# A change to a kernel

A Trainium2 kernel in raw Bass. Each change is traced through the code before it is run; then its result is given, and at the end why.

## The inputs

From the reference program:

~~~python
D_MODEL = 1024
BATCH = 1
SEQ = 512
DEPTH = 2
DEC_BATCH = 1
DEC_SEQ = 32
PAST_LEN = 128
CHUNK = 64
N_EVEN = (DEPTH + 1) // 2
N_ODD = DEPTH // 2
ALPHA = (2 * DEPTH) ** 0.25
BETA = (8 * DEPTH) ** -0.25
LN_EPS = 1e-5
D_MIX = D_MODEL
GLA_HEADS = 4
GLA_DV = D_MIX // 2 // GLA_HEADS
GLA_DK = GLA_DV // 2
GLA_GATE_RANK = 16
GLA_GATE_TAU = 16.0
POOL_GROUPS = 4
POOL_WIDTH = D_MIX // 2
POOL_CH = POOL_WIDTH // POOL_GROUPS
POOL_WINDOWS = (2, 4, 8, 16)
POOL_HIST = 15
D_IN_EVEN = 2 * GLA_HEADS * GLA_DK + 2 * GLA_HEADS * GLA_DV + GLA_GATE_RANK + POOL_WIDTH
MLA_HEADS = 8
MLA_NOPE = 64
MLA_ROPE = 32
MLA_V = 64
MLA_Q_RANK = 256
MLA_KV_RANK = 128
ROPE_THETA = 10000.0
ATTN_Q_BLOCK = 128
MLA_SCALE = (MLA_NOPE + MLA_ROPE) ** -0.5
GMLP_GROUPS = 4
GMLP_WIDTH = D_MIX - MLA_HEADS * MLA_V
GMLP_CH = GMLP_WIDTH // GMLP_GROUPS
GMLP_CHUNK = 128
D_IN_ODD = MLA_Q_RANK + MLA_KV_RANK + MLA_ROPE + 2 * GMLP_WIDTH
N_GROUPS = 4
EXPERTS_PER_GROUP = 8
TOP_K = 2
~~~

The reference program's inputs, by name, type and shape:

~~~text
x_prompt: float32 [1, 512, 1024]
x_sample: float32 [1, 32, 1024]
state_gla: float32 [1, 1, 4, 64, 128]
state_pool: float32 [1, 1, 15, 512]
cache_mla_ckv: float32 [1, 1, 128, 128]
cache_mla_kpe: float32 [1, 1, 128, 32]
w_in_even: float32 [1, 1024, 2064]
w_gate_up: float32 [1, 16, 256]
b_gate: float32 [1, 256]
gla_norm_g: float32 [1, 128]
pool_w: float32 [1, 4, 128, 128]
pool_scale: float32 [1, 512]
w_out_even: float32 [1, 1024, 1024]
w_in_odd: float32 [1, 1024, 1440]
mla_q_norm_g: float32 [1, 256]
mla_w_uq: float32 [1, 256, 768]
mla_kv_norm_g: float32 [1, 128]
mla_w_uk: float32 [1, 128, 512]
mla_w_uv: float32 [1, 128, 512]
gmlp_norm_g: float32 [1, 512]
gmlp_norm_b: float32 [1, 512]
gmlp_ws: float32 [1, 4, 128, 128]
gmlp_bs: float32 [1, 4, 128]
w_out_odd: float32 [1, 1024, 1024]
ln_mix_g: float32 [2, 1024]
ln_mix_b: float32 [2, 1024]
router_group_w: float32 [2, 1024, 4]
router_group_b: float32 [2, 4]
router_expert_w: float32 [2, 1024, 32]
router_expert_b: float32 [2, 32]
expert_w1: float32 [2, 32, 1024, 256]
expert_w3: float32 [2, 32, 1024, 256]
expert_w2: float32 [2, 32, 256, 1024]
ln_ffn_g: float32 [2, 1024]
ln_ffn_b: float32 [2, 1024]
~~~

## The kernel

This version passes the check below. Parts that the changes do not touch are left out, as marked.

~~~python
import concourse.bass as bass
from concourse import mybir
from contextlib import ExitStack
import numpy as np
F32 = mybir.dt.float32
I32 = mybir.dt.int32
U32 = mybir.dt.uint32
ALU = mybir.AluOpType
ACT = mybir.ActivationFunctionType
AX = mybir.AxisListType
P = 128
DM = 1024
KT = DM // P
SEQ, DEC, PAST = 512, 32, 128
TOK = SEQ + DEC
ROWS = [128, 128, 128, 128, 32]
NT = len(ROWS)
DEPTH = 2
ALPHA = float((2 * DEPTH) ** 0.25)
EPS = 1e-5
NE, DE = 32, 256
NG, EPG = 4, 8
SLOTS = 64
OVER = 2 * TOK // SLOTS + 1
MAXB = NE + OVER
PAIRS, NPAIR = NE // 2, MAXB // 2
SLOT13, SLOT2 = 3, 4
PEELED = PAIRS - 1
# ... lines 29 to 32 left out
HALF = DM // 2
W13, W2 = 2 * KT * 2 * DE, 2 * 2 * DM
SBUF = 16512
MAP = {"ident": 0, "gates": 128, "x_tok": 144, "first": 5264, "second": 5264 + 4 * W13, "rest": 5264 + 4 * W13 + 2 * W2, "end": 53214}
TABLE, ROUTER, INDEX = 5744, 6312, 6640
# ... lines 38 to 41 left out
GH, GK, GV, GR = 4, 64, 128, 16
# ... lines 43 to 46 left out
def constant_table():
# ... lines 48 to 57 left out
    for layer, order in enumerate(ORDERS):
# ... lines 59 to 68 left out
        before = (i[:, None] - P) > (i[None, :] - w)
# ... lines 70 to 84 left out
    for g in ("all", "route", "even", "rope"):
        first = at
# ... lines 87 to 91 left out
class Constants:
    def __init__(self, span, S, group, name):
        first, width = S.places["group " + group]
# ... lines 95 to 99 left out
class Span:
    def __init__(self, nc, prefix, first, last):
        self.nc, self.prefix, self.at, self.last = nc, prefix, first, last
    def __call__(self, name, shape, dt=F32):
        size = -(-int(np.prod(shape[1:])) // 8) * 8
        assert self.at + size <= self.last, (name, self.at, size, self.last)
        tile = self.nc.alloc_sbuf_tensor_at(self.prefix + name, shape, dt, offset=SBUF + 4 * self.at)
        self.at += size
        return tile[:]
def rest(nc, prefix, first, last=None):
    return Span(nc, prefix, MAP["rest"] + first, MAP["end"] if last is None else MAP["rest"] + last)
class Stage(ExitStack):
    def __init__(self, nc, prefix):
        super().__init__()
        self.nc, self.prefix, self.sems = nc, prefix, []
    def sem(self, name):
        self.sems.append(self.nc.alloc_semaphore(self.prefix + "s_" + name))
        return self.sems[-1]
    def named(self, part):
        return lambda name: self.sem(part + name)
    def __exit__(self, *exc):
        out = super().__exit__(*exc)
        if exc[0] is None and self.sems:
            self.nc.clear_and_free_semaphores(self.sems)
            self.nc.all_engine_barrier()
        return out
class Chain:
    def __init__(self, sem):
        self.sem, self.n = sem, 0
    def inc(self, ins):
        ins.then_inc(self.sem, 1)
        self.n += 1
        return self.n
class Part:
    def __init__(self, sync, scalar, vector, gpsimd, tensor):
        self.sync, self.scalar, self.vector, self.gpsimd, self.tensor = sync, scalar, vector, gpsimd, tensor
# ... lines 136 to 138 left out
        self.S, self.layer = S, layer
# ... lines 140 to 145 left out
    def load13(self, sp, pair, experts=None):
# ... lines 147 to 150 left out
    def load2(self, sp, pair, experts=None):
# ... lines 152 to 155 left out
    for _ in range(times):
        T.matmul(bank[:, 0:P], ident, ident, start=True, stop=True)
class Logits:
    def __init__(self, nc, S, W, order, banks):
        self.nc, self.S, self.W, self.order, self.banks = nc, S, W, order, banks
        prefix = f"lg{W.layer}_"
        self.first, self.width = S.places["group route"]
# ... lines 163 to 165 left out
        self.wr, self.bias = small("wr", [P, KT, NG + NE]), small("bias", [P, NG + NE])
        self.loaded, self.tabled, self.turned, self.copied, self.ready = (W.sem("logits_" + x) for x in ("loaded", "tabled", "turned", "copied", "ready"))
    def load(self, sp):
        layer = self.W.layer
# ... lines 170 to 187 left out
                mm = self.nc.tensor.transpose(self.S.bank[self.banks[m % 4]][:, q * P:q * P + n], self.S.x_tok[0:n, t, k * P:(k + 1) * P], self.S.ident("ident")[0:n, 0:n])
# ... lines 189 to 200 left out
    def product(self, pe, i):
        n = ROWS[self.order[i]]
        if i == 0:
            pe.wait_ge(self.loaded, 32)
        pe.wait_ge(self.copied, 2 * i + 2)
        for k in range(KT):
            mm = self.nc.tensor.matmul(self.place(i, n), self.ring[:, i % 2, k, 0:n], self.wr[:, k, :], start=(k == 0), stop=(k == KT - 1))
        mm.then_inc(self.ready, 1)
# ... lines 209 to 211 left out
        for h, bank in enumerate((lower, upper)):
# ... lines 213 to 219 left out
def residual(V, lower, upper, t, x_tok, s):
    n = ROWS[t]
    parts = [(lower[0:n, :], HALF), (upper[0:n, :], HALF)] if t < 4 else [(lower[DEC * q:DEC * (q + 1), 0:256], 256) for q in range(4)]
    for i, (y, width) in enumerate(parts):
        cols = slice(i * width, (i + 1) * width)
        ins = V.scalar_tensor_tensor(s[0:n, cols], x_tok[0:n, t, cols], ALPHA, y, ALU.mult, ALU.add)
# ... lines 226 to 230 left out
    for _ in range(3):
# ... lines 232 to 237 left out
class RowNorm:
    def __init__(self, nc, sb, sem, name, ring, small=None):
        self.nc, self.ring = nc, ring
        self.g, self.b = sb(name + "_g", [P, DM]), sb(name + "_b", [P, DM])
        sb = small or sb
        self.st, self.mv, self.rstd = sb(name + "_st", [P, ring, 12]), sb(name + "_mv", [P, ring, 2]), sb(name + "_rstd", [P, ring])
        self.half, self.tmp = sb(name + "_half", [P, ring]), sb(name + "_tmp", [P, ring])
        self.done = sem(name + "_done")
        self.chain = Chain(sem(name + "_dve"))
    def link(self, dve, ins):
        dve.wait_ge(self.chain.sem, self.chain.inc(ins))
    def statistics(self, dve, i, n, src):
        V, r = self.nc.vector, i % self.ring
        for h in range(2):
            ins = V.bn_stats(self.st[0:n, r, 6 * h:6 * h + 6], src[0:n, h * HALF:(h + 1) * HALF])
        self.link(dve, ins)
        self.link(dve, V.bn_aggr(self.mv[0:n, r, :], self.st[0:n, r, :]))
        inverse_root(V, lambda ins: self.link(dve, ins), self.rstd[0:n, r:r + 1], self.half[0:n, r:r + 1], self.tmp[0:n, r:r + 1], self.mv[0:n, r, 1:2])
    def finish(self, dve, i, n, src, dst):
        V, r = self.nc.vector, i % self.ring
        self.link(dve, V.scalar_tensor_tensor(src[0:n, :], src[0:n, :], self.mv[0:n, r, 0:1], self.g[0:n, :], ALU.subtract, ALU.mult))
        V.scalar_tensor_tensor(dst[0:n, :], src[0:n, :], self.rstd[0:n, r:r + 1], self.b[0:n, :], ALU.mult, ALU.add).then_inc(self.done, 1)
# ... lines 260 to 262 left out
        for h, bank in enumerate((lower, upper)):
# ... lines 264 to 270 left out
def even_mixer(nc, S, W):
    bank, x_tok, ident = S.bank, S.x_tok, S.ident("ident")
# ... lines 273 to 281 left out
    R = W.logits = Logits(nc, S, W, ORDERS[0], [0, 1, 4, 5])
    sem, A = W.named("m0_"), MAP["first"]
    sb = Span(nc, "m0_", A, A + 2 * W13)
    w = [sb(f"w{c}", [P, KT, 512]) for c in range(4)]
    wo = Span(nc, "m0_", MAP["second"], MAP["rest"])("wo", [P, KT, DM])
    sb = rest(nc, "m0_", 6016)
# ... lines 288 to 291 left out
    sb = rest(nc, "m0_", 0)
# ... lines 293 to 297 left out
    C = Constants(sb, S, "even", "const")
    sb = Span(nc, "m0_", A + 2 * W13, A + 3 * W13)
# ... lines 300 to 314 left out
    sb = Span(nc, "m0_", A + 3 * W13, A + 4 * W13)
    xT = sb("xT", [P, KT, TOK])
    ln = RowNorm(nc, sb, sem, "mix", 2)
    W.mixed = ln.done
# ... lines 319 to 327 left out
    x_in, c_in, g_in, up_in, small, ln_in = [sem(f"x_in{i}") for i in range(3)], sem("c_in"), sem("g_in"), sem("up_in"), sem("small"), sem("ln_in")
# ... lines 329 to 336 left out
    dch, ach = Chain(sem("d_chain")), Chain(sem("a_chain"))
    D = S.d
    def sync(sp):
# ... lines 340 to 353 left out
        for j, dst in ((1, S.o["gla_state_sample"]), (4, S.o["gla_state_prompt"])):
            sp.wait_ge(d_st, CDONE[j + 1])
            src = state_s if j == 1 else state
# ... lines 357 to 373 left out
    def scalar(act):
        A = nc.scalar
        def alink(ins):
            act.wait_ge(ach.sem, ach.inc(ins))
# ... lines 378 to 402 left out
        ins = A.activation(la[0:DEC, 4, :], bank[5][0:DEC, 0:256], ACT.Abs)
# ... lines 404 to 410 left out
        def evacuate(j, c):
# ... lines 412 to 420 left out
            dst = (qk[0:n, j % 3, :], v[0:n, j % 3, :], r[0:n, j % 3, :], xp[0:n, j % 4, :])[c]
            src = bank[c % 2][0:n, :] if j != 1 else bank[0][DEC * c:DEC * (c + 1), :]
# ... lines 423 to 469 left out
    def vector(dve):
        V = nc.vector
        def link(ins):
            dve.wait_ge(dch.sem, dch.inc(ins))
# ... lines 474 to 500 left out
        for j, t in enumerate(ORDER):
            n = ROWS[t]
            nch, w_ = NCH[j], min(64, n)
            st = state if t < 4 else state_s
# ... lines 505 to 518 left out
            for h in range(2):
                hs = slice(64 * h, 64 * h + 64)
# ... lines 521 to 533 left out
            for c in range(nch):
                dve.wait_ge(p_sps, j + 1)
                dve.wait_ge(p_oc, CDONE[j] + c + 1)
                for m in range(2):
                    for h in range(2):
                        hs = slice(64 * h, 64 * h + 64)
# ... lines 540 to 545 left out
            for h in range(GH):
                hs = slice(h * GV, (h + 1) * GV)
# ... lines 548 to 552 left out
    def gpsimd(pool):
        for j, dst in ((1, S.o["pool_state_sample"]), (4, S.o["pool_state_prompt"])):
            n = ROWS[ORDER[j]]
            pool.wait_ge(in_sb, 4 * j + 4)
            pool.dma_start(dst[0, 0], xp[n - 15:n, j % 4, :]).then_inc(S.out_pool, 16)
        pool.wait_ge(S.out_pool, 32)
    def tensor(pe):
        T = nc.tensor
# ... lines 561 to 646 left out
        for j, t in enumerate(ORDER):
            n = ROWS[t]
            nch, w_ = NCH[j], min(64, n)
            st = state if t < 4 else state_s
# ... lines 651 to 693 left out
            for g, win in enumerate((2, 4, 8, 16)):
                now = C(f"first{win}" if t == 0 else f"window{win}")[0:n, 0:n]
                parts = [(xp[0:n, j % 4, g * P:(g + 1) * P], now)]
# ... lines 697 to 727 left out
def odd_mixer(nc, S, W):
    bank, x_tok, ident, D = S.bank, S.x_tok, S.ident("ident"), S.d
    KEYS = SEQ + PAST + DEC
    FIRST, FW = [0, AW, AW + MW], [AW, MW, MW]
    KPOS = [0, 128, 256, 384, SEQ + PAST]
    if True:
        front, late, back = (Span(nc, "m1_", MAP["first"] + i * W13, MAP["first"] + (i + 2) * W13) for i in (0, 2, 4))
        sb = late
# ... lines 736 to 740 left out
        with Stage(nc, "m1w_") as wc, ExitStack() as inner:
# ... lines 742 to 748 left out
            C = Constants(pb, S, "rope", "const")
            gates = S.gates
            yin = [val[:, 0:4, :].rearrange("p a n -> p (a n)").rearrange("p (k d) -> p k d", k=2), pb("y1", [P, 2, DM])[:]]
# ... lines 752 to 754 left out
            y_in = [sem("y_in0"), sem("y_in1")]
            ln_w, lnT_w = sem("ln_w"), sem("lnT_w")
# ... lines 757 to 790 left out
            dch, ach, gch = Chain(sem("d_chain")), Chain(sem("a_chain")), Chain(sem("g_chain"))
            block = pc.enter_context(nc.Block(no_gpsimd_drain=True))
            @block.sync
            def _(sp):
# ... lines 795 to 811 left out
                for t, n in enumerate(ROWS):
                    sp.wait_ge(d_n, t + 1)
                    sp.wait_ge(d_kpe, t + 1)
                    part = (lambda a: a[0, 0, t * P:t * P + n, :]) if t < 4 else (lambda a: a[0, 0])
                    which = "prompt" if t < 4 else "sample"
                    sp.dma_start(part(S.o["mla_ckv_" + which]), ckvn[0:n, t, :]).then_inc(S.out_done, 16)
                    sp.dma_start(part(S.o["mla_kpe_" + which]), kst[0:n, t, MN:QW]).then_inc(S.out_done, 16)
                sp.wait_ge(g_vn, NT)
                sp.dma_start(S.o["gmlp_v_sample"][0, 0], gv[0:DEC, (NT - 1) % 2, :]).then_inc(S.out_done, 16)
                sp.wait_ge(S.out_done, S.OUT_ODD)
            @block.scalar
            def _(act):
                A = nc.scalar
                def alink(ins):
                    act.wait_ge(ach.sem, ach.inc(ins))
                act.dma_start(fgT[:], D["ln_ffn_g"][0].rearrange("(k p) -> p k", p=P), allow_slow_non_contiguous=True).then_inc(lnT_w, 16)
                act.dma_start(fbT[:], D["ln_ffn_b"][0].rearrange("(k p) -> p k", p=P), allow_slow_non_contiguous=True).then_inc(lnT_w, 16)
                def turned_z(t):
# ... lines 830 to 833 left out
                    for k in range(KT):
                        ins = A.activation(xT[:, k, t * P:t * P + n], bank[4 + k // 4][:, (k % 4) * P:(k % 4) * P + n], ACT.Identity,
                                           bias=fbT[:, k:k + 1], scale=fgT[:, k:k + 1])
                    ins.then_inc(a_z, 1)
                def evacuate(t, c):
                    n, i = ROWS[t], 3 * t + c
                    act.wait_ge(p_in, i + 1)
                    src = bank[i % 2][0:n, 0:FW[c]] if t < 4 else bank[0][DEC * c:DEC * (c + 1), 0:FW[c]]
                    if c == 0:
# ... lines 843 to 845 left out
                        A.activation(lat[0:n, t % 2, :], src, ACT.Copy).then_inc(in_sb, 1)
                    elif c == 1:
                        A.activation(u[0:n, t, :], src, ACT.Gelu_apprx_tanh).then_inc(in_sb, 1)
                    else:
                        if t >= 2:
                            act.wait_ge(p_gate, t - 1)
                        A.activation(gv[0:n, t % 2, :], src, ACT.Gelu_apprx_tanh).then_inc(in_sb, 1)
# ... lines 853 to 866 left out
                def deviations(t):
                    n = ROWS[t]
                    act.wait_ge(d_ss, t + 1)
                    A.activation(rs[0:n, t % 2, :], ss[0:n, t % 2, :], ACT.Sqrt).then_inc(a_rs, 1)
                    act.wait_ge(d_vv, t + 1)
                    A.activation(vrs[0:n, :], vve[0:n, :], ACT.Sqrt).then_inc(a_vrs, 1)
# ... lines 873 to 878 left out
                for dst, src in ((qg, D["mla_q_norm_g"][0:1, :].to_broadcast([P, QR])), (kg, D["mla_kv_norm_g"][0:1, :].to_broadcast([P, P])),
# ... lines 880 to 882 left out
                    act.dma_start(dst[:], src).then_inc(small, 16)
# ... lines 884 to 888 left out
                for t, n in enumerate(ROWS):
# ... lines 890 to 899 left out
                    A.activation(ckvT[:, KPOS[t]:KPOS[t] + n], bank[3][:, 256:256 + n], ACT.Copy).then_inc(a_cqT, 1)
# ... lines 901 to 928 left out
            def _(dve):
                V = nc.vector
                def link(ins):
                    dve.wait_ge(dch.sem, dch.inc(ins))
                link(V.memset(kst[:], 0.0))
                dve.sem_inc(d_zero, 1)
                def summed(t):
                    n = ROWS[t]
                    src = x_tok[0:n, t, :]
                    dve.wait_ge(y_in[t % 2], 16 * (t // 2 + 1))
                    for k in range(2):
                        link(V.scalar_tensor_tensor(src, yin[t % 2][0:n, k, :], gates[0:n, ORDERS[0].index(t), k:k + 1], src, ALU.mult, ALU.add))
                    dve.sem_inc(d_sum, 1)
                    for h in range(2):
                        ins = V.bn_stats(fst[0:n, 6 * h:6 * h + 6], src[:, h * HALF:(h + 1) * HALF])
                    link(ins)
                    link(V.bn_aggr(fmv[0:n, :], fst[0:n, :]))
                    inverse_root(V, link, frs[0:n, :], fhalf[0:n, :], ftmp[0:n, :], fmv[0:n, 1:2])
                    V.tensor_scalar(src, src, fmv[0:n, 0:1], frs[0:n, :], ALU.subtract, ALU.mult).then_inc(d_z, 1)
# ... lines 948 to 954 left out
                dve.sem_inc(d_ws, 1)
# ... lines 956 to 959 left out
                def statistics(t):
                    n = ROWS[t]
                    dve.wait_ge(a_ss, t + 1)
                    V.tensor_scalar(ss[0:n, t % 2, 0:1], ss[0:n, t % 2, 0:1], 1.0 / QR, EPS, ALU.mult, ALU.add)
                    link(V.tensor_scalar(ss[0:n, t % 2, 1:2], ss[0:n, t % 2, 1:2], 1.0 / P, EPS, ALU.mult, ALU.add))
                    V.reciprocal(ss[0:n, t % 2, :], ss[0:n, t % 2, :]).then_inc(d_ss, 1)
                    dve.wait_ge(in_sb, 3 * t + 3)
                    link(V.bn_stats(vst[0:n, :], gv[0:n, t % 2, :]))
                    link(V.bn_aggr(vmv[0:n, :], vst[0:n, :]))
                    link(V.tensor_scalar(vve[0:n, :], vmv[0:n, 1:2], EPS, None, ALU.add))
                    V.reciprocal(vve[0:n, :], vve[0:n, :]).then_inc(d_vv, 1)
# ... lines 971 to 978 left out
                for t, n in enumerate(ROWS):
# ... lines 980 to 991 left out
                    V.tensor_scalar(gv[0:n, i, :], gv[0:n, i, :], vmv[0:n, 0:1], vrs[0:n, :], ALU.subtract, ALU.mult).then_inc(d_vs, 1)
# ... lines 993 to 998 left out
                    rotate((lo, hi), lo, hi, [qt[0:n, k, :, :] for k in range(4)], cos.unsqueeze(1).to_broadcast([n, MH, R2]),
                           sin.unsqueeze(1).to_broadcast([n, MH, R2])).then_inc(d_rope, 1)
# ... lines 1001 to 1012 left out
            def _(pool):
                G = nc.gpsimd
                G.memset(qT[QW:P, :, :], 0.0).then_inc(g_zero, 1)
                G.memset(kT[QW:P, :, :], 0.0).then_inc(g_zero, 1)
                pool.wait_ge(g_zero, 2)
                pool.wait_ge(small, 128)
                pool.wait_ge(ln_w, 32)
                def tokens(t):
                    n = ROWS[t]
                    pool.wait_ge(p_z, t + 1)
                    G.tensor_tensor(x_tok[0:n, t, :], x_tok[0:n, t, :], fg[0:n, :], ALU.mult).then_inc(g_gain, 1)
                    pool.wait_ge(g_gain, t + 1)
                    G.tensor_tensor(x_tok[0:n, t, :], x_tok[0:n, t, :], fb[0:n, :], ALU.add).then_inc(g_tok, 1)
                for t, n in enumerate(ROWS):
                    i = t % 2
                    pool.wait_ge(d_vs, t + 1)
                    pool.wait_ge(gch.sem, gch.inc(G.tensor_tensor(gv[0:n, i, :], gv[0:n, i, :], vg[0:n, :], ALU.mult)))
                    G.tensor_tensor(gv[0:n, i, :], gv[0:n, i, :], vb[0:n, :], ALU.add).then_inc(g_vn, 1)
                    tokens(t)
                pool.wait_ge(g_vn, NT)
                pool.wait_ge(g_tok, NT)
            @block.tensor
            def _(pe):
# ... lines 1036 to 1061 left out
                def small_transposes(slot, rows, latents):
# ... lines 1063 to 1066 left out
                    T.transpose(bank[3][0:QW, 384:384 + rows], kst[0:rows, slot, :], ident[0:rows, 0:rows]).then_inc(p_small, 1)
# ... lines 1068 to 1149 left out
        if True:
# ... lines 1151 to 1155 left out
            ln = RowNorm(nc, ab, sem, "mix", 2, rest(nc, "m1a_", INDEX + KT * DEC))
# ... lines 1157 to 1164 left out
            wo_in, ln_in = sem("wo_in"), sem("ln_in")
            p_s, d_nb, a_p, p_pT, d_pT, p_o, d_att, p_u, a_u, p_att, a_att, p_y, d_y = (
                sem(x) for x in ("p_s", "d_nb", "a_p", "p_pT", "d_pT", "p_o", "d_att", "p_u", "a_u", "p_att", "a_att", "p_y", "d_y"))
            dch = Chain(sem("d_chain"))
            R = W.logits = Logits(nc, S, W, ORDERS[1], [3, 4, 5, 0])
            items = [(t, h) for t in range(NT) for h in range(MH)]
            KB = [[(k, k * P, P) for k in range(t + 1)] for t in range(4)] + [[(4, SEQ, PAST), (5, SEQ + PAST, DEC)]]
            WIDTH = [sum(r for _, _, r in b) for b in KB]
            N_ITEMS = len(items)
            def sync(sp):
                sp.dma_start(wo[:], D["w_out_odd"][0].rearrange("(k p) n -> p k n", p=P)).then_inc(wo_in, 16)
                sp.dma_start(ln.g[:], D["ln_mix_g"][1:2, :].to_broadcast([P, DM])).then_inc(ln_in, 16)
                sp.dma_start(ln.b[:], D["ln_mix_b"][1:2, :].to_broadcast([P, DM])).then_inc(ln_in, 16)
                R.load(sp)
                W.load13(sp, 0)
                W.load13(sp, 1)
                for t, n in enumerate(ROWS):
                    if t == 3:
                        sp.wait_ge(p_pT, N_ITEMS)
                        R.load_table(sp)
                        sp.wait_ge(p_y, NT - 1)
                        sp.wait_ge(p_o, N_ITEMS)
                        W.load13(sp, 2)
                        W.load2(sp, 2)
                        W.load2(sp, 3)
                        sp.wait_ge(p_y, NT)
                        W.load2(sp, 0)
                        W.load2(sp, 1)
                    sp.wait_ge(ln.done, t + 1)
                    sp.dma_start(S.x_rows[t * P:t * P + n, :], x_tok[0:n, t, :]).then_inc(S.x_stored, 16)
            def tensor(pe):
                T = nc.tensor
                def scores(i):
                    t, h = items[i]
                    n, first = ROWS[t], KB[t][0][1]
                    if i >= 3:
                        pe.wait_ge(a_p, i - 2)
                    T.matmul(bank[i % 3][0:n, 0:WIDTH[t]], qT[:, h, t * P:t * P + n], kT[:, h, first:first + WIDTH[t]], start=True, stop=True).then_inc(p_s, 1)
# ... lines 1203 to 1286 left out
            def scalar(act):
                A = nc.scalar
                def turned_u(t, source):
# ... lines 1290 to 1294 left out
                    A.activation(cat[:, 4:8, 0:n], bank[source][:].rearrange("p (k n) -> p k n", k=4)[:, :, 0:n], ACT.Copy).then_inc(a_u, 1)
                def turned_att(t, source):
# ... lines 1297 to 1299 left out
                    A.activation(cat[:, 0:4, 0:n], bank[source][:].rearrange("p (k n) -> p k n", k=4)[:, :, 0:n], ACT.Copy).then_inc(a_att, 1)
# ... lines 1301 to 1315 left out
            def vector(dve):
                V = nc.vector
                def link(ins):
                    dve.wait_ge(dch.sem, dch.inc(ins))
# ... lines 1320 to 1329 left out
                def turned(i):
# ... lines 1331 to 1337 left out
                    else:
                        V.tensor_copy(pT[:, i % 4, 0, 0:n], bank[3 + i % 2][:, 0:n])
                        V.tensor_copy(pT[0:DEC, i % 4, 1, 0:n], bank[3 + i % 2][0:DEC, P:P + n]).then_inc(d_pT, 1)
                def normalise(t):
# ... lines 1342 to 1347 left out
                    V.tensor_tensor(att[0:n, :, :], bank[5][0:n, :].rearrange("p (h d) -> p h d", h=MH),
                                    den[0:n, t % 2, :].unsqueeze(2).to_broadcast([n, MH, MV]), ALU.mult).then_inc(d_att, 1)
                def output(t):
# ... lines 1351 to 1353 left out
                    dve.sem_inc(d_y, 1)
# ... lines 1355 to 1358 left out
                for i in range(N_ITEMS):
# ... lines 1360 to 1369 left out
                    if h == 2 and t >= 2:
                        if t == 2:
                            dve.wait_ge(ln_in, 32)
# ... lines 1373 to 1379 left out
            def gpsimd(pool):
                pool.wait_ge(ln.done, NT)
            return Part(sync, scalar, vector, gpsimd, tensor)
def moe(nc, S, W):
    bank, x_tok, ident, gates = S.bank, S.x_tok, S.ident("ident"), S.gates
    layer = W.layer
    L = f"l{layer}_"
    if True:
        sb = rest(nc, L, INDEX)
        meta = sb("meta", [1, 64], I32)
# ... lines 1390 to 1397 left out
        if True:
            rs = W.named("r_")
            R = W.logits
            C, bias = R.constant, R.bias
            SAMPLE, FINAL = R.order.index(4), NT - 1
# ... lines 1403 to 1433 left out
            dch = Chain(rs("d_chain"))
            def sync(sp):
                pass
            def gpsimd(pool):
                bound = pool.to_reg(TOK - 1)
                pool.wait_ge(S.x_stored, 16 * NT * (layer + 1))
                pool.wait_ge(d_gather, 1)
                for j in range(2):
                    nc.gpsimd.indirect_dma_start(
                        out=xg[:, j, :], out_offset=None, in_=S.x_rows,
                        in_offset=bass.IndirectOffsetOnAxis(ap=gidx[:, j:j + 1].bitcast(U32), axis=0),
                        bounds_check=bound, oob_is_err=False).then_inc(xg_in[j], 16)
            def tensor(pe):
# ... lines 1447 to 1462 left out
                for half in range(2):
                    pe.wait_ge(d_place, half + 1)
# ... lines 1465 to 1471 left out
            def scalar(act):
                for s in (slice(0, EARLY), slice(EARLY, NT)):
                    act.wait_ge(a_ready, 1 if s.start == 0 else 2)
                    nc.scalar.activation(ge[:, s, :], ge[:, s, :], ACT.Exp).then_inc(a_exp, 1)
                    nc.scalar.activation(ed[:, s], dv[:, s], ACT.Exp).then_inc(a_exp, 1)
            def vector(dve):
                V = nc.vector
                def link(ins):
                    dve.wait_ge(dch.sem, dch.inc(ins))
# ... lines 1481 to 1484 left out
                def choose(first, last):
# ... lines 1486 to 1520 left out
                    V.tensor_tensor(A[:, s, :], oh[:, s, 0, :], oh[:, s, 1, :], ALU.add).then_inc(d_top, 1)
                    V.tensor_tensor(ge[:, s, :], g8[:, s, 0:NG], gm[:, s, 0:1].to_broadcast([P, c, NG]), ALU.subtract)
                    V.tensor_tensor(dv[:, s], ev[:, s, 1], ev[:, s, 0], ALU.subtract).then_inc(a_ready, 1)
# ... lines 1524 to 1532 left out
                for half in range(2):
                    s = slice(NT * half, NT * (half + 1))
                    V.tensor_tensor(ohp[:, s, :], C("iota")[:, 0:SLOTS].unsqueeze(1).to_broadcast([P, NT, SLOTS]),
                                    rank[:, s].unsqueeze(2).to_broadcast([P, NT, SLOTS]), ALU.is_equal).then_inc(d_place, 1)
# ... lines 1537 to 1543 left out
                V.tensor_scalar(gidx[:, 0:PAIRS], sidx[:, 0:PAIRS], 1, None, ALU.arith_shift_right).then_inc(d_gather, 1)
                link(V.tensor_scalar(cmp9, C("fills")[0:NE, :], cnt, None, ALU.is_lt))
                link(V.reduce_sum(nblk, cmp9[:, 1:9], AX.X))
                V.tensor_copy(nblkb, nblk.to_broadcast([NE, P])).then_inc(d_blocks, 1)
# ... lines 1548 to 1574 left out
                for c in range(2):
                    ins = V.tensor_scalar(sidx[SLOTS * c:SLOTS * (c + 1), PAIRS:NPAIR], MORE_PS[:, c:OVER:2], ABSENT, None, ALU.add)
                link(ins)
                V.tensor_scalar(gidx[:, PAIRS:NPAIR], sidx[:, PAIRS:NPAIR], 1, None, ALU.arith_shift_right)
# ... lines 1579 to 1583 left out
                V.tensor_scalar(meta[:, MAXB:MAXB + 1], nb1[0:1, :], float(PAIRS), None, ALU.add)
                link(V.tensor_copy(need[:, 0:NPAIR], C("iota")[0:1, 0:NPAIR]))
                V.memset(gidx[:, NPAIR:NPAIR + 2], TOK)
                V.tensor_copy(meta[:, 0:NE], C("iota")[0:1, 0:NE])
                V.tensor_copy(need[:, MAXB:MAXB + NPAIR - PAIRS], C("iota")[0:1, PAIRS:NPAIR])
                V.memset(need[:, PEELED:PEELED + 1], PEELED - SLOT13 + 1)
                V.memset(need[:, MAXB - 1:MAXB], PEELED - SLOT2 + 1)
                V.tensor_scalar(meta[:, NE:MAXB], row, float(NE - 1), None, ALU.min).then_inc(d_meta, 1)
            routing = Part(sync, scalar, vector, gpsimd, tensor)
        if True:
            eb, es = rest(nc, L, 4 * DM, TABLE + 2 * P), W.named("e_")
            ysb = rest(nc, L, 2 * DM)("e_y", [P, 2, DM])
            xT = eb("e_xT", [P, KT, P])
            sil = eb("e_sil", [P, DE])
            hid = eb("e_hid", [P, DE])
            hidT = eb("e_hidT", [P, 2, P])
            X_PS, UP_PS, HID_PS, Y_PS = bank[0:2], bank[2], bank[3], bank[4:6]
            y_out = [es(f"y_out{j}") for j in range(2)]
# ... lines 1602 to 1607 stand in the diff
                    W.load13(sp, b)
                    if b + SLOT2 - SLOT13 < PEELED:
                        sp.wait_ge(y_ps, b - SLOT13 + 1)
                        W.load2(sp, b - SLOT13 + SLOT2)
                sp.wait_ge(d_meta, 1)
                end = sp.value_load(meta[0:1, MAXB:MAXB + 1], min_val=PAIRS, max_val=NPAIR)
                with sp.Fori(PEELED, end, 1) as b:
                    e = [sp.value_load(meta[0:1, bass.ds(b * 2 + c, 1)], min_val=0, max_val=NE - 1) for c in range(2)]
                    up_done = sp.value_load(need[0:1, bass.ds(b, 1)], min_val=1, max_val=NPAIR)
                    down_done = sp.value_load(need[0:1, bass.ds(b + (MAXB - PAIRS), 1)], min_val=1, max_val=NPAIR)
                    sp.wait_ge(h_ps, up_done)
                    W.load13(sp, PEELED, e)
                    sp.wait_ge(y_ps, down_done)
                    W.load2(sp, PEELED, e)
            def gpsimd(pool):
                pool.sem_inc(g_cp, PEELED)
                pool.sem_inc(s_cp, PEELED)
# ... lines 1625 to 1635 left out
                for b in range(PEELED):
# ... lines 1637 to 1639 left out
                    if b + 3 <= PEELED:
                        pool.wait_ge(xT_ps, 2 * b + 4)
                        gather((b + 3) % 2, gidx[:, b + 3:b + 4])
                    pool.wait_ge(y_sb, 2 * b + 2)
                    scatter(b % 2, sidx[:, b:b + 1])
                pool.wait_ge(d_meta, 1)
                end = pool.value_load(meta[0:1, MAXB:MAXB + 1], min_val=PAIRS, max_val=NPAIR)
                with pool.Fori(PEELED, end, 1) as b:
# ... lines 1648 to 1650 left out
                    pool.sem_inc(going, 1)
                    gather(1, gcur[:])
                    nc.gpsimd.tensor_copy(scur[:], sidx[:, bass.ds(b, 1)]).then_inc(s_cp, 1)
                    pool.wait_ge(s_cp, b + 1)
                    pool.wait_ge(y_sb, b * 2 + 2)
                    pool.sem_inc(going, 1)
                    scatter(1, scur[:])
# ... lines 1658 to 1663 stand in the diff
                    for k in ks:
                        mm = T.transpose(X_PS[k // 4][:, (k % 4) * P:(k % 4 + 1) * P], xg[:, j, k:DM:KT], ident)
                        if k % 4 == 3:
                            mm.then_inc(xT_ps, 1)
                def up_products(pair):
                    for k in range(KT):
                        for c in range(2):
                            mm = T.matmul(UP_PS[SLOTS * c:SLOTS * (c + 1), :], xT[:, k, SLOTS * c:SLOTS * (c + 1)],
                                          W.w13(pair, c)[:, :, k, :], start=(k == 0), stop=(k == KT - 1))
                    mm.then_inc(h_ps, 1)
                def hid_transposes():
                    for f in range(2):
                        mm = T.transpose(HID_PS[:, f * P:(f + 1) * P], hid[:, f:DE:2], ident)
                    mm.then_inc(hT_ps, 1)
                def down_products(pair):
                    for h in range(2):
                        for f in range(2):
                            for c in range(2):
                                mm = T.matmul(Y_PS[h][SLOTS * c:SLOTS * (c + 1), :], hidT[:, f, SLOTS * c:SLOTS * (c + 1)],
                                              W.w2(pair, c)[:, f, h * HALF:(h + 1) * HALF], start=(f == 0), stop=(f == 1))
                        mm.then_inc((y_half, y_ps)[h], 1)
                keep_busy(T, bank[7], ident, 8)
# ... lines 1686 to 1691 left out
                for b in range(PEELED):
                    pe.wait_ge(W.in13[b % SLOT13], 64 * (b // SLOT13 + 1))
                    pe.wait_ge(xT_sb, 2 * b + 2)
# ... lines 1695 to 1697 left out
                    pe.wait_ge(hid_sb, b + 1)
                    hid_transposes()
                    x_transposes((b + 1) % 2, range(5, KT))
                    if b == 0:
                        pe.wait_ge(d_meta, 1)
                    pe.wait_ge(W.in2[b % SLOT2], 32 * (b // SLOT2 + 1))
                    pe.wait_ge(hT_sb, b + 1)
# ... lines 1705 to 1711 stand in the diff
                    up_products(PEELED)
                    pe.wait_ge(xg_in[1], b * 16 - 16 * (PAIRS // 2 - 2))
                    x_transposes(1, range(0, 5))
                    pe.wait_ge(hid_sb, b + 1)
                    hid_transposes()
                    x_transposes(1, range(5, KT))
                    pe.wait_ge(W.in2[PEELED % SLOT2], (b + (PEELED // SLOT2 + 1 - PEELED)) * 32)
                    pe.wait_ge(hT_sb, b + 1)
                    pe.wait_ge(y_sb, b * 2)
                    down_products(PEELED)
            def scalar(act):
                A = nc.scalar
                def x_copy(turned, h):
                    act.wait_ge(xT_ps, turned)
                    A.activation(xT[:, 4 * h:4 * h + 4, :].rearrange("p k n -> p (k n)"), X_PS[h][:], ACT.Copy).then_inc(xT_sb, 1)
                def swish(done):
                    act.wait_ge(h_ps, done)
                    A.activation(sil[:], UP_PS[:, 0:DE], ACT.Silu).then_inc(h_sil, 1)
                act.wait_ge(a_exp, 4)
                for h in range(2):
                    x_copy(1 + h, h)
                act.wait_ge(S.x_stored, 16 * NT * (layer + 1))
                act.wait_ge(d_meta, 1)
                for b in range(PEELED):
                    swish(b + 1)
# ... lines 1737 to 1743 stand in the diff
                    for h in range(2):
                        x_copy(b * 2 + (3 + h), h)
            def vector(dve):
                V = nc.vector
                def gate(done):
                    dve.wait_ge(h_sil, done)
                    V.tensor_tensor(hid[:], sil[:], UP_PS[:, DE:2 * DE], ALU.mult).then_inc(hid_sb, 1)
# ... lines 1751 to 1753 left out
                def y_copy(j, done):
                    for h in range(2):
                        dve.wait_ge((y_half, y_ps)[h], done)
                        V.tensor_copy(ysb[:, j, h * HALF:(h + 1) * HALF], Y_PS[h][:]).then_inc(y_sb, 1)
                for b in range(PEELED):
# ... lines 1759 to 1762 left out
                    y_copy(b % 2, b + 1)
                dve.wait_ge(d_meta, 1)
                end = dve.value_load(meta[0:1, MAXB:MAXB + 1], min_val=PAIRS, max_val=NPAIR)
                with dve.Fori(PEELED, end, 1) as b:
                    gate(b + 1)
                    hid_copy(b + 1)
# ... lines 1769 to 1894 stand in the diff
        S.d, S.o, S.places = d, o, places
        S.ident = Constants(Span(nc, "", MAP["ident"], MAP["gates"]), S, "all", "ident")
        S.gates = Span(nc, "", MAP["gates"], MAP["x_tok"])("gates", [P, NT, 2])
        S.x_tok = Span(nc, "", MAP["x_tok"], MAP["first"])("x_tok", [P, NT, DM])
        weights = Span(nc, "", MAP["first"], MAP["rest"])
        S.slot13 = [weights(f"first{j}", [P, 2, W13 // 2]) for j in range(SLOT13)]
        third = [weights(f"second{j}", [P, 2, W2 // 2]) for j in (2, 3)]
        S.slot2 = [weights(f"second{j}", [P, 2, W2 // 2]) for j in (0, 1)] + third
        S.bank = [ctx.enter_context(nc.psum_tensor(f"bank{i}", [P, 512], F32)) for i in range(8)]
        S.out_done = ctx.enter_context(nc.semaphore("out_done"))
        S.x_stored = ctx.enter_context(nc.semaphore("x_stored"))
        S.out_pool = ctx.enter_context(nc.semaphore("out_pool"))
        S.x_rows = nc.dram_tensor("x_rows", [TOK, DM], F32, kind="Internal").ap()
        S.y_rows = nc.dram_tensor("y_rows", [2 * TOK, DM], F32, kind="Internal").ap()
# ... lines 1909 to 1918 stand in the diff
                sp.wait_ge(S.out_done, S.OUT_ODD)
                sp.wait_ge(S.out_pool, 32)
class State:
    pass
_OUTS = [("y_prompt", (1, SEQ, DM)), ("y_sample", (1, DEC, DM)),
         ("gla_state_prompt", (1, 1, GH, GK, GV)), ("gla_state_sample", (1, 1, GH, GK, GV)),
         ("pool_state_prompt", (1, 1, 15, 512)), ("pool_state_sample", (1, 1, 15, 512)),
         ("mla_ckv_prompt", (1, 1, SEQ, P)), ("mla_ckv_sample", (1, 1, DEC, P)),
         ("mla_kpe_prompt", (1, 1, SEQ, MR)), ("mla_kpe_sample", (1, 1, DEC, MR)),
         ("gmlp_v_sample", (1, 1, DEC, MW))]
# ... lines 1929 to 1948 left out
~~~

## The check

Each version is built for the chip and then run in the instruction-level simulator with its race detector on. The run must end, and the outputs must be finite and agree with the reference within bounds. A version can fail by a data race, a semaphore race, a deadlock, NaN or inf, wrong values, a read of memory that it has not written, or a refusal by the build. The simulator fills memory that was never written with NaN and refuses most reads of bytes that still belong to an earlier tile.

## Change 1, to the kernel above

~~~diff
--- before.py
+++ after.py
@@ -1602,6 +1602,8 @@
             xT_ps, xT_sb, h_ps = es("xT_ps"), es("xT_sb"), es("h_ps")
             h_sil, hid_sb, hT_ps, hT_sb, y_half, y_ps, y_sb = (es(x) for x in ("h_sil", "hid_sb", "hT_ps", "hT_sb", "y_half", "y_ps", "y_sb"))
             going, g_cp, s_cp = es("going"), es("g_cp"), es("s_cp")
+            E = W.experts = State()
+            E.h_ps, E.y_sb, E.xT_sb, E.x_scaled, E.scattered = h_ps, y_sb, xT_sb, es("x_scaled"), es("scattered")
             def sync(sp):
                 for b in range(SLOT13, PEELED):
                     sp.wait_ge(h_ps, b - SLOT13 + 1)
@@ -1658,6 +1660,7 @@
                     pool.wait_ge(xg_in[1], b * 16 - 16 * (PAIRS // 2 - 2))
                     pool.wait_ge(y_out[1], b * 16 - 16 * (PAIRS // 2 - 1))
                 pool.wait_ge(y_out[0], 16 * (PAIRS // 2))
+                pool.sem_inc(E.scattered, 1)
             def tensor(pe):
                 T = nc.tensor
                 def x_transposes(j, ks):
@@ -1705,7 +1708,7 @@
                     if b >= 1:
                         pe.wait_ge(y_sb, 2 * b)
                     down_products(b)
-                end = pe.value_load(meta[0:1, MAXB:MAXB + 1], min_val=PAIRS, max_val=NPAIR)
+                end = E.pe_end = pe.value_load(meta[0:1, MAXB:MAXB + 1], min_val=PAIRS, max_val=NPAIR)
                 with pe.Fori(PEELED, end, 1) as b:
                     pe.wait_ge(W.in13[PEELED % SLOT13], (b + (PEELED // SLOT13 + 1 - PEELED)) * 64)
                     pe.wait_ge(xT_sb, b * 2 + 2)
@@ -1737,7 +1740,7 @@
                     for h in range(2):
                         x_copy(2 * b + 3 + h, h)
                     if b < NT:
-                        A.activation(x_tok[0:ROWS[b], b, :], x_tok[0:ROWS[b], b, :], ACT.Copy, scale=ALPHA)
+                        A.activation(x_tok[0:ROWS[b], b, :], x_tok[0:ROWS[b], b, :], ACT.Copy, scale=ALPHA).then_inc(E.x_scaled, 1)
                 end = act.value_load(meta[0:1, MAXB:MAXB + 1], min_val=PAIRS, max_val=NPAIR)
                 with act.Fori(PEELED, end, 1) as b:
                     swish(b + 1)
@@ -1769,126 +1772,141 @@
                     dve.wait_ge(y_out[1], b * 16 - 16 * (PAIRS // 2))
                     y_copy(1, b + 1)
             return routing, Part(sync, scalar, vector, gpsimd, tensor)
-def combine_last(nc, S, layer):
-    bank, x_tok, ident, gates = S.bank, S.x_tok, S.ident("ident"), S.gates
-    with Stage(nc, f"c{layer}_") as cc:
-        cb, cs = Span(nc, f"c{layer}_", MAP["first"], MAP["first"] + 2 * W13), cc.sem
-        yin = cb("y", [P, NT, 2, DM])
-        out = cb("out", [P, 2, DM])
-        weight = cb("weight", [P, 2 * NT, P])
-        g, b = cb("ffn_g", [P, DM]), cb("ffn_b", [P, DM])
-        st, mv, ve, rstd = cb("st", [P, 2, 12]), cb("mv", [P, 2, 2]), cb("ve", [P, 2]), cb("rstd", [P, 2])
-        y_in = [cs(f"y_in{t}") for t in range(NT)]
-        ln_w, d_weight, p_sum, d_var, a_root, d_out = cs("ln_w"), cs("d_weight"), cs("p_sum"), cs("d_var"), cs("a_root"), cs("d_out")
-        stored = [cs(f"stored{j}") for j in range(2)]
-        dch = Chain(cs("d_chain"))
-        block = cc.enter_context(nc.Block(no_gpsimd_drain=True))
-        @block.sync
-        def _(sp):
-            for t, n in enumerate(ROWS):
-                sp.dma_start(yin[0:n, t, :, :], S.y_pairs[t * P:t * P + n, :, :]).then_inc(y_in[t], 16)
-                if t == 0:
-                    sp.dma_start(g[:], S.d["ln_ffn_g"][layer:layer + 1, :].to_broadcast([P, DM])).then_inc(ln_w, 16)
-                    sp.dma_start(b[:], S.d["ln_ffn_b"][layer:layer + 1, :].to_broadcast([P, DM])).then_inc(ln_w, 16)
-            for t, n in enumerate(ROWS):
-                sp.wait_ge(d_out, t + 1)
-                dst = S.o["y_prompt"][0, t * P:t * P + n, :] if t < 4 else S.o["y_sample"][0, :, :]
-                sp.dma_start(dst, out[0:n, t % 2, :]).then_inc(stored[t % 2], 16)
-            sp.wait_ge(stored[0], 48)
-            sp.wait_ge(stored[1], 32)
-        @block.tensor
-        def _(pe):
-            T = nc.tensor
-            def product(t, w, src, start, stop):
-                n = ROWS[t]
-                for h in range(2):
-                    mm = T.matmul(bank[2 * (t % 4) + h][0:n, :], w[0:n, 0:n], src[0:n, h * HALF:(h + 1) * HALF], start=start, stop=stop)
-                return mm
-            def residual_part(t):
-                if t >= 4:
-                    pe.wait_ge(d_out, t - 3)
-                product(t, ident, x_tok[:, t, :], True, False)
-            residual_part(0)
-            for t in range(NT):
-                pe.wait_ge(d_weight, t + 1)
-                pe.wait_ge(y_in[t], 16)
-                product(t, weight[:, 2 * t, :], yin[:, t, 0, :], False, False)
-                product(t, weight[:, 2 * t + 1, :], yin[:, t, 1, :], False, True).then_inc(p_sum, 1)
-                if t + 1 < NT:
-                    residual_part(t + 1)
-        @block.scalar
-        def _(act):
-            A = nc.scalar
-            for t, n in enumerate(ROWS):
-                act.wait_ge(d_var, t + 1)
-                if t >= 2:
-                    act.wait_ge(d_out, t - 1)
-                A.activation(rstd[0:n, t % 2:t % 2 + 1], ve[0:n, t % 2:t % 2 + 1], ACT.Sqrt).then_inc(a_root, 1)
-        @block.vector
-        def _(dve):
-            V = nc.vector
-            def link(ins):
-                dve.wait_ge(dch.sem, dch.inc(ins))
-            for t in range(NT):
-                for k in range(2):
-                    ins = V.tensor_scalar(weight[:, 2 * t + k, :], ident, gates[:, t, k:k + 1], None, ALU.mult)
-                ins.then_inc(d_weight, 1)
-            def statistics(t):
-                n, j = ROWS[t], t % 2
-                dve.wait_ge(p_sum, t + 1)
-                for h in range(2):
-                    ins = V.bn_stats(st[0:n, j, 6 * h:6 * h + 6], bank[2 * (t % 4) + h][0:n, :])
-                link(ins)
-                link(V.bn_aggr(mv[0:n, j, :], st[0:n, j, :]))
-                if t >= 2:
-                    dve.wait_ge(a_root, t - 1)
-                link(V.tensor_scalar(ve[0:n, j:j + 1], mv[0:n, j, 1:2], EPS, None, ALU.add))
-                V.reciprocal(ve[0:n, j:j + 1], ve[0:n, j:j + 1]).then_inc(d_var, 1)
-            def finish(t):
-                n, j = ROWS[t], t % 2
-                if t == 0:
-                    dve.wait_ge(ln_w, 32)
-                if t >= 2:
-                    dve.wait_ge(stored[j], 16 * (t // 2))
-                for h in range(2):
-                    hs = slice(h * HALF, (h + 1) * HALF)
-                    ins = V.scalar_tensor_tensor(out[0:n, j, hs], bank[2 * (t % 4) + h][0:n, :], mv[0:n, j, 0:1], g[0:n, hs], ALU.subtract, ALU.mult)
-                link(ins)
-                dve.wait_ge(a_root, t + 1)
-                V.scalar_tensor_tensor(out[0:n, j, :], out[0:n, j, :], rstd[0:n, j:j + 1], b[0:n, :], ALU.mult, ALU.add).then_inc(d_out, 1)
-            for t in range(NT):
-                statistics(t)
-                finish(t)
-        @block.gpsimd
-        def _(pool):
-            pool.wait_ge(d_out, NT)
-def layer_block(nc, W, mixer, routing, experts):
+def last_sum(nc, S, W):
+    bank, x_tok, ident, gates, E = S.bank, S.x_tok, S.ident("ident"), S.gates, W.experts
+    sem = W.named("c_")
+    FULL, SAMPLE = range(NT - 1), NT - 1
+    BANKS = [(6, 7), (2, 3), (4, 5), (0, 1)]
+    sb = Span(nc, "c_", MAP["first"] + W13, MAP["first"] + 3 * W13)
+    y = sb("y", [P, NT, 2, DM])
+    g, b = sb("ffn_g", [P, DM]), sb("ffn_b", [P, DM])
+    sb = Span(nc, "c_", MAP["second"], MAP["rest"])
+    z = sb("z", [P, NT, DM])
+    weight = sb("weight", [P, 2 * NT - 2, P])
+    st, mv = sb("st", [P, NT, 12]), sb("mv", [P, NT, 2])
+    inverse, minus, rstd, shift = (sb(x, [P, NT]) for x in ("inverse", "minus", "rstd", "shift"))
+    ln_in, d_weight, p_sum, d_var, a_root, a_norm, d_gain, g_out, d_out, stored = (
+        sem(x) for x in ("ln_in", "d_weight", "p_sum", "d_var", "a_root", "a_norm", "d_gain", "g_out", "d_out", "stored"))
+    y_in = [sem(f"y_in{t}") for t in range(NT)]
+    dch, ach = Chain(sem("d_chain")), Chain(sem("a_chain"))
+    def sync(sp):
+        sp.wait_ge(E.h_ps, PEELED)
+        sp.dma_start(g, S.d["ln_ffn_g"][1:2, :].to_broadcast([P, DM])).then_inc(ln_in, 16)
+        sp.dma_start(b, S.d["ln_ffn_b"][1:2, :].to_broadcast([P, DM])).then_inc(ln_in, 16)
+        sp.wait_ge(E.scattered, 1)
+        for t in (0, SAMPLE, 1, 2, 3):
+            sp.dma_start(y[0:ROWS[t], t, :, :], S.y_pairs[t * P:t * P + ROWS[t], :, :]).then_inc(y_in[t], 16)
+        sp.wait_ge(d_out, 1)
+        sp.dma_start(S.o["y_sample"][0, :, :], z[0:DEC, SAMPLE, :]).then_inc(stored, 16)
+        for t in range(3):
+            sp.wait_ge(g_out, t + 1)
+            sp.dma_start(S.o["y_prompt"][0, t * P:(t + 1) * P, :], z[:, t, :]).then_inc(stored, 16)
+        for h in range(2):
+            sp.wait_ge(d_out, h + 2)
+            sp.dma_start(S.o["y_prompt"][0, 3 * P:4 * P, h * HALF:(h + 1) * HALF], z[:, 3, h * HALF:(h + 1) * HALF]).then_inc(stored, 16)
+        sp.wait_ge(stored, 16 * 6)
+    def tensor(pe):
+        T = nc.tensor
+        def product(t, left, right, start, stop):
+            for h in range(2):
+                mm = T.matmul(bank[BANKS[t][h]][:], left, right[:, h * HALF:(h + 1) * HALF], start=start, stop=stop)
+            return mm
+        pe.wait_ge(E.x_scaled, NT)
+        product(0, ident, x_tok[:, 0, :], True, False)
+        pe.wait_ge(E.y_sb, E.pe_end * 2)
+        product(1, ident, x_tok[:, 1, :], True, False)
+        product(2, ident, x_tok[:, 2, :], True, False)
+        pe.wait_ge(E.xT_sb, E.pe_end * 2 + 2)
+        product(3, ident, x_tok[:, 3, :], True, False)
+        for t in FULL:
+            pe.wait_ge(d_weight, t + 1)
+            pe.wait_ge(y_in[t], 16)
+            product(t, weight[:, 2 * t, :], y[:, t, 0, :], False, False)
+            product(t, weight[:, 2 * t + 1, :], y[:, t, 1, :], False, True).then_inc(p_sum, 1)
+    def scalar(act):
+        A = nc.scalar
+        def alink(ins):
+            act.wait_ge(ach.sem, ach.inc(ins))
+        def root(t, n):
+            return A.activation(rstd[0:n, t:t + 1], inverse[0:n, t:t + 1], ACT.Sqrt)
+        A.activation(rstd[:, SAMPLE:], ident[:, 0:1], ACT.Sqrt)
+        act.wait_ge(d_var, 1)
+        root(SAMPLE, DEC).then_inc(a_root, 1)
+        for t in FULL:
+            act.wait_ge(d_var, t + 2)
+            alink(root(t, P))
+            alink(A.activation(shift[:, t:t + 1], minus[:, t:t + 1], ACT.Identity, scale=rstd[:, t:t + 1]))
+            for h in range(2):
+                A.activation(z[:, t, h * HALF:(h + 1) * HALF], bank[BANKS[t][h]][:], ACT.Identity,
+                             bias=shift[:, t:t + 1], scale=rstd[:, t:t + 1]).then_inc(a_norm, 1)
+    def vector(dve):
+        V = nc.vector
+        def link(ins):
+            dve.wait_ge(dch.sem, dch.inc(ins))
+        for t in FULL:
+            for k in range(2):
+                ins = V.tensor_scalar(weight[:, 2 * t + k, :], ident, gates[:, t, k:k + 1], None, ALU.mult)
+            ins.then_inc(d_weight, 1)
+        def statistics(t, halves):
+            n = ROWS[t]
+            for h in range(2):
+                ins = V.bn_stats(st[0:n, t, 6 * h:6 * h + 6], halves[h])
+            link(ins)
+            link(V.bn_aggr(mv[0:n, t, :], st[0:n, t, :]))
+            V.tensor_scalar(minus[0:n, t:t + 1], mv[0:n, t, 0:1], -1.0, None, ALU.mult)
+            link(V.tensor_scalar(inverse[0:n, t:t + 1], mv[0:n, t, 1:2], EPS, None, ALU.add))
+            V.reciprocal(inverse[0:n, t:t + 1], inverse[0:n, t:t + 1]).then_inc(d_var, 1)
+        def summed(t):
+            dve.wait_ge(p_sum, t + 1)
+            statistics(t, [bank[BANKS[t][h]][:] for h in range(2)])
+        s, n = z[0:DEC, SAMPLE, :], DEC
+        dve.wait_ge(E.x_scaled, NT)
+        dve.wait_ge(y_in[SAMPLE], 16)
+        link(V.scalar_tensor_tensor(s, y[0:n, SAMPLE, 0, :], gates[0:n, SAMPLE, 0:1], x_tok[0:n, SAMPLE, :], ALU.mult, ALU.add))
+        link(V.scalar_tensor_tensor(s, y[0:n, SAMPLE, 1, :], gates[0:n, SAMPLE, 1:2], s, ALU.mult, ALU.add))
+        statistics(SAMPLE, [s[:, h * HALF:(h + 1) * HALF] for h in range(2)])
+        dve.wait_ge(ln_in, 32)
+        link(V.scalar_tensor_tensor(s, s, mv[0:n, SAMPLE, 0:1], g[0:n, :], ALU.subtract, ALU.mult))
+        dve.wait_ge(a_root, 1)
+        V.scalar_tensor_tensor(s, s, rstd[0:n, SAMPLE:], b[0:n, :], ALU.mult, ALU.add).then_inc(d_out, 1)
+        summed(0)
+        for t in range(1, NT - 1):
+            summed(t)
+            dve.wait_ge(a_norm, 2 * t)
+            V.tensor_tensor(z[:, t - 1, :], z[:, t - 1, :], g, ALU.mult).then_inc(d_gain, 1)
+        for h in range(2):
+            half = z[:, 3, h * HALF:(h + 1) * HALF]
+            dve.wait_ge(a_norm, 7 + h)
+            link(V.tensor_tensor(half, half, g[:, h * HALF:(h + 1) * HALF], ALU.mult))
+            V.tensor_tensor(half, half, b[:, h * HALF:(h + 1) * HALF], ALU.add).then_inc(d_out, 1)
+    def gpsimd(pool):
+        pool.wait_ge(ln_in, 32)
+        for t in range(3):
+            pool.wait_ge(d_gain, t + 1)
+            nc.gpsimd.tensor_tensor(z[:, t, :], z[:, t, :], b, ALU.add).then_inc(g_out, 1)
+    return Part(sync, scalar, vector, gpsimd, tensor)
+def layer_block(nc, *parts):
     with nc.Block(no_gpsimd_drain=True) as block:
         @block.sync
         def _(sp):
-            mixer.sync(sp)
-            routing.sync(sp)
-            experts.sync(sp)
+            for part in parts:
+                part.sync(sp)
         @block.scalar
         def _(act):
-            mixer.scalar(act)
-            routing.scalar(act)
-            experts.scalar(act)
+            for part in parts:
+                part.scalar(act)
         @block.vector
         def _(dve):
-            mixer.vector(dve)
-            routing.vector(dve)
-            experts.vector(dve)
+            for part in parts:
+                part.vector(dve)
         @block.gpsimd
         def _(pool):
-            mixer.gpsimd(pool)
-            routing.gpsimd(pool)
-            experts.gpsimd(pool)
+            for part in parts:
+                part.gpsimd(pool)
         @block.tensor
         def _(pe):
-            mixer.tensor(pe)
-            routing.tensor(pe)
-            experts.tensor(pe)
+            for part in parts:
+                part.tensor(pe)
 def stream_step(nc, d, o, places):
     with ExitStack() as ctx:
         S = State()
@@ -1909,10 +1927,9 @@
         S.y_pairs = S.y_rows.rearrange("(t k) c -> t k c", k=2)
         S.OUT_ODD = 16 * (4 + 2 * NT + 1)
         with Weights(nc, S, 0) as W:
-            layer_block(nc, W, even_mixer(nc, S, W), *moe(nc, S, W))
+            layer_block(nc, even_mixer(nc, S, W), *moe(nc, S, W))
         with Weights(nc, S, 1) as W:
-            layer_block(nc, W, odd_mixer(nc, S, W), *moe(nc, S, W))
-        combine_last(nc, S, 1)
+            layer_block(nc, odd_mixer(nc, S, W), *moe(nc, S, W), last_sum(nc, S, W))
         with nc.Block(no_gpsimd_drain=True) as block:
             @block.sync
             def _(sp):
~~~

### Trace

1. Hunks in order.
 - `moe` gets `E = W.experts` with `h_ps`, `y_sb`, `xT_sb` and new semaphores `x_scaled`, `scattered`.
 - Pool adds `sem_inc(E.scattered, 1)` after its last waits.
 - PE keeps `end` as `E.pe_end`.
 - ACT's scaling of `x_tok` now increments `x_scaled`.
 - `combine_last` (own Stage and Block) is replaced by `last_sum`, a fourth part of layer 1's block. It has tiles in the weight slots, all eight banks, and semaphores under `c_`.
 - `layer_block` takes a list of parts.

2. Addresses, in words. W13 = 8192 and W2 = 4096. The slots of `first` are 5264, 13456 and 21648, ending at 29840. `third` covers 29840 to 38032 (slots 2 and 3 of `slot2`). Slots 0 and 1 of `slot2` start at 38032 and 42128 and end at 46224. `y` is 10240 words, 13456 to 23696; `g` ends at 24720 and `b` at 25744, below 29840. `z` is 38032 to 43152, `weight` ends at 44176, `st` at 44240, `mv` at 44256, and four tiles of 8 end at 44288. Both spans fit.

3. Which slots does the dynamic loop still use? 15 % 3 = 0 and 15 % 4 = 3, so `slot13[0]` (5264 to 13456) and `slot2[3]` (33936 to 38032). Neither meets the new tiles.

4. Could the `g` and `b` DMAs overwrite live weights? They lie in `slot13[2]`, last used by pair 14. `sp.wait_ge(E.h_ps, PEELED)` waits for 15, which `up_products(14)` gives. That product had itself waited on the load, so the load is ordered too.

5. Does `scattered` cover all scatters? Parity 0 has pairs 0, 2 .. 14, eight scatters, and the wait is 16 * 8 = 128. Parity 1 has seven peeled scatters plus one per trip; at b = 15 the wait is 240 - 112 = 128 = 8 * 16, and the last trip keeps the relation. The minimum `end` of 16 gives at least one trip. The increment follows both waits in the sequencer, so the `y` loads read landed rows. `y` also covers `slot13[1]`, whose pair 13 finished earlier.

6. PE banks. `product(0)` uses 6 and 7. The experts' pairs use 0 to 5, and `keep_busy` puts bank 7 on PE only. Routing readers of bank 6 or 7 on DVE precede `d_meta`, which PE waits for at b = 0. The body of routing is left out, but `d_meta` is its last printed increment.
 Banks 2 and 3 are read by `swish`, `gate` and `hid_copy`, and 4 and 5 by `y_copy`. `y_sb` gains 2 per pair, so its total is 2 * end, exactly the wait, and those reads precede the last `y_copy`.
 Banks 0 and 1 follow `x_copy`: 2 at first, 2 per pair, total 2 * end + 2, again the exact wait. No count is unreachable.

7. Does a second `start=True` clear another open sum? Eight halves occupy eight separate banks, each with one start and four matmuls before its four readers. The zero region is a single bank on trn2, as the Trainium skill's PSUM page says, so open groups do not disturb each other. Operands are [128,128] and [128,512], fp32; one output fills one bank.

8. `x_tok` scaling: `if b < NT` gives five increments within 15 trips. PE and DVE both wait for 5, replacing the removed block boundary. Layer 0 leaves both new semaphores unwaited, and the clear comes after the block ends. `E.pe_end` is assigned in experts.tensor, which runs before `last_sum` on the same engine; `pe_end * 2 + 2` has the form of the existing `b * 2 + 2`.

9. DVE writes `weight` in `slot2[1]` with no new wait. Its own preceding `y_copy` waited for `y_ps` = end, so all down products, pair 13 included, are complete. All DVE reads and writes there are behind that. `gates[:, t, k]` is indexed as the removed code indexed it.

10. ACT's first new instruction writes `rstd[:, SAMPLE:]`, also in `slot2[1]`, with no wait. Is pair 13 done? The last `x_copy` needed transposes of a trip b >= 15, issued after `down_products(13)`, and the TensorE page has matmuls completing in program order. That closes the cross-engine side.

11. The same write meets `root(SAMPLE, DEC)` on partitions 0 to 31, column 4. Only `d_var` stands between them, and DVE does not wait for the warm-up, so this is a write after write on ACT without a semaphore. The later write must win, and the skill describes ACT's queue as strict FIFO; its stale case is a read after a write. DVE reads only after `a_root`, raised by the second write. Values are right in order. Whether the detector objects to same-engine overlapping writes is not shown; the passing code does link `need`'s copy before its overlapping memset, which leaves a doubt.

12. Tail, sample. Two linked multiply-adds form z = alpha x + y0 g0 + y1 g1, and `s` is linked before `bn_stats`. `minus` is written before the linked `inverse`, so one `d_var` covers both. `d_var` is 1 here. ACT's `root` gives `a_root` 1, and DVE's last step gives `d_out` 1.

13. Tail, full tiles. At t = 0, `d_var` 2 meets `t + 2`; at t = 3, 5 meets 5. ACT links `root`, then `shift` = -mean * rstd, then reads the bank as scale * x + shift, which is (x - mean) * rstd. DVE's reads of that bank precede `d_var`, and DVE next reads another pair of banks, so no two engines share a bank.
 `a_norm` is 2, 4, 6 for tiles 0 to 2, matching `2 * t` at t = 1, 2, 3; tile 3's halves are 7 and 8. `d_gain` reaches 3, Pool adds `b` in SBUF only, and `g_out` reaches 3.

14. Stores: one sample, three tiles, two halves, so `stored` = 96 = 16 * 6. `d_out` values 2 and 3 match `h + 2`. Pool ends without its old `d_out` wait, but SP has waited for `g_out` 3, so no Pool write or increment is pending at the clear. `ln_in` is awaited at the full 32 by DVE and Pool. No wait forms a cycle.

15. Weighing. Slots, banks, counts and formulas agree. The riskiest cross-engine access is the early residual product into reused banks, closed by `pe.wait_ge(E.y_sb, E.pe_end * 2)` and its `xT_sb` companion. The remaining exposure is the unlinked warm-up write of `rstd`, which would appear as a data race if same-engine overlapping writes are checked; FIFO order argues against it. The forecast is a pass.

Verdict before the run: it passes the check (chance of passing: 70 in 100).

### Result

The version failed with a data race.

~~~text
RaceCondition: Single-core race (core 0)
WRITE(c_rstd_4536) without proper synchronization with prior op WRITE(c_rstd_4536) which is Activation instruction #460, but this WRITE is only synchronized with Activation instructions through #457.
Prior Instruction I-5097 : ACT Activation out=[dt.float32@c_rstd_4536_set+4:[[5, 128], [1, 1]]] in=[dt.float32@ident_49_set:[[128, 128], [1, 1]], 0, 1, 0] func=ActivationFunctionType.Sqrt 
Current Instruction I-5099 : ACT Activation wait:S[w1_s_c_d_var]>=1 out=[dt.float32@c_rstd_4536_set+4:[[5, 32], [1, 1]]] in=[dt.float32@c_inverse_4534_set+4:[[5, 32], [1, 1]], 0, 1, 0] func=ActivationFunctionType.Sqrt  update:S[w1_s_c_a_root]++1
~~~

## Trying a fix

Step 11 found this: prior #460 is the warm-up write of `rstd[:, SAMPLE:]`, the current write is `root(SAMPLE, DEC)`, and ACT is synchronized only through #457. `d_var` >= 1 says nothing about #460. One repair has ACT await that write's completion; `alink` supplies it.

~~~diff
--- before.py
+++ after.py
@@ -1830,5 +1830,5 @@
         def root(t, n):
             return A.activation(rstd[0:n, t:t + 1], inverse[0:n, t:t + 1], ACT.Sqrt)
-        A.activation(rstd[:, SAMPLE:], ident[:, 0:1], ACT.Sqrt)
+        alink(A.activation(rstd[:, SAMPLE:], ident[:, 0:1], ACT.Sqrt))
         act.wait_ge(d_var, 1)
         root(SAMPLE, DEC).then_inc(a_root, 1)
~~~

`alink` raises `a_chain` at the warm-up's completion and ACT waits for that count before `root(SAMPLE, DEC)`, so the two overlapping writes are ordered. `ach` counts one more, and the later links follow from its own counter. No tile or semaphore is added, and the wait depends only on ACT's own write. The remaining risk is a fault in the later full-tile tail that this stop hid; its printed waits and counts agree. Chance of passing: 88 in 100.

The patched version passed the check.

The run confirms that waiting for the warm-up's completion removes the race; the patched version was not run on a chip. The patch cures the fault and keeps the early `Sqrt`. It gives up only that ACT could go on to its `d_var` wait while the warm-up was still running. Sending the warm-up to `shift[:, SAMPLE:]`, which no printed line uses, was another place to mend, but that was not run.

## Why change 1 failed

The message sets the rule: two overlapping ACT writes need a wait or an explicit drain that covers the first one's completion, though ACT issues both. The removed code reused an `rstd` column only after `d_out`, which DVE raised after waiting for the earlier write's `a_root`. Harm on a chip stays unclear: the Trainium skill's PSUM page calls ScalarE's queue strict FIFO, and its ScalarE page says back-to-back ACTIVATEs overlap; the simulator's run does not show in which order two such writes would land there.

The trace in hindsight. Step 11 had the exact pair and then concluded "Values are right in order", taking queue order for completion order; step 15 repeated "FIFO order argues against it".

The printed code pointed the other way. `link(V.tensor_copy(need[:, 0:NPAIR], C("iota")[0:1, 0:NPAIR]))` waits before `V.memset(need[:, PEELED:PEELED + 1], PEELED - SLOT13 + 1)` overwrites element 15 of those 25, a write after write on one engine. Step 11 cited this and still left it as a doubt. In the new part `alink` stood ready, and the warm-up did not use it.

Step 5 is incomplete: `y` ends at 23696, past 21648, so it also enters `slot13[2]`; the wait on `h_ps` for 15 covers that. Step 7 miscounts: each bank gets three matmuls, the residual product and two weighted ones, and has two readers, `bn_stats` on DVE and the normalising activation on ACT; its conclusion about the banks is unaffected. Step 10 holds: the patched version still writes the warm-up into `slot2[1]` with no added wait on another engine, and it passed.

To carry over. When an instruction is added, even a warm-up whose result is never read, check whether its output overlaps another write on the same engine. For two such writes on ACT this race detector wants a wait or an explicit drain that covers the first one's completion; a wait on another engine's signal serves if that signal comes after a wait, direct or through other engines, for the first write or a later compute instruction of its engine. Matmuls on one row tile that add into one sum are a different case: the patched version passes with no wait between the two weighted products of a tile.
